# A change to a kernel

A Trainium2 kernel in raw Bass. Each change is traced through the code before it is run; then its result is given, and at the end why.

## The inputs

From the reference program:

~~~python
D_MODEL = 2048
BATCH = 1
SEQ = 256
DEPTH = 2
N_MIXERS = 2
POOL_WINDOWS = (2, 4, 8, 16)
N_POOL_GROUPS = 4
POOL_GROUP_DIM = D_MODEL // N_POOL_GROUPS
ATTN_PATTERNS = ((128, 1), (512, 4), (2048, 16))
N_ATTN_GROUPS = 3
HEAD_DIM = 128
N_SLOTS = 8
GROUP_WIDTH = N_SLOTS * HEAD_DIM
QKV_WIDTH = 3 * N_ATTN_GROUPS * GROUP_WIDTH
BLOCK = 128
N_TOTAL_HEADS = N_ATTN_GROUPS * N_SLOTS
D_FF = 4 * D_MODEL
LN_EPS = 1e-5
DEEPNORM_ALPHA = (2 * DEPTH) ** 0.25
DEEPNORM_BETA = (8 * DEPTH) ** -0.25
N_POOL_LAYERS = (DEPTH + 1) // 2
N_ATTN_LAYERS = DEPTH // 2
DEPTH_2 = 1
MIX_WIDTH = D_MODEL
SSM_WIDTH = MIX_WIDTH // 2
SSM_GROUP = 16
SSM_GROUPS = SSM_WIDTH // SSM_GROUP
SSM_STATE = 64
DT_MIN = 1e-3
DT_MAX = 1e-1
QK_NOPE_DIM = 128
QK_ROPE_DIM = 64
V_HEAD_DIM = 128
MLA_WIDTH = MIX_WIDTH - SSM_WIDTH
MLA_HEADS = MLA_WIDTH // V_HEAD_DIM
Q_LORA_RANK = D_MODEL // 4
KV_LORA_RANK = D_MODEL // 8
ROPE_THETA = 10000.0
Q_BLOCK = 128
CONV_WIDTH = 3
RMS_EPS = 1e-6
def setup_inputs(seed=0):
    out = dict(first_inputs(seed))
    for name, value in second_inputs(seed + 1).items():
        if name != "x":
            out[name + "_2"] = value
    return out
def setup_inputs(seed=0):
    import zlib
    import numpy as np
    out = dict(_drawn_inputs(seed))
    spreads = {}
    factors = {'attn_norm_w_2': 3.322,
     'ssm_lambda_re_2': 200.0,
     'ssm_lambda_im_2': 32.088,
     'ssm_log_dt_2': 35.856,
     'ssm_b_re_2': 44.576,
     'ssm_b_im_2': 45.088,
     'ssm_c_re_2': 44.448,
     'ssm_c_im_2': 44.68,
     'ssm_b_glu_2': 3.357}
    for name, (base, spread) in spreads.items():
        noise = np.random.default_rng([zlib.crc32(name.encode()), seed]).standard_normal(out[name].shape)
        drawn = base * np.exp(spread * noise) if base else spread * noise
        out[name] = __import__('jax').numpy.asarray(drawn.astype(out[name].dtype))
    for name, factor in factors.items():
        out[name] = (out[name] * factor).astype(out[name].dtype)
    return out
~~~

## The kernel

This version passes the check below. Parts that the changes do not touch are left out, as marked.

~~~python
from contextlib import ExitStack
import concourse.bass as bass
from concourse import mybir
F32 = mybir.dt.float32
F32R = mybir.dt.float32r
I32 = mybir.dt.int32
ALU = mybir.AluOpType
ACT = mybir.ActivationFunctionType
AX = mybir.AxisListType
P = 128
T = 256
D = 2048
# ... lines 13 to 16 left out
SLOTS = 4
CW = 2048
# ... lines 19 to 91 left out
W_PARTS = ((0, 0, 1), (0, 1, 2), (0, 2, 3), (0, 3, 4), (1, 0, 2), (1, 2, 4), (2, 0, 2), (2, 2, 4), (3, 0, 2), (3, 2, 4))
ENDS = [n for n, (_, _, j1) in enumerate(W_PARTS) if j1 == 4]
INNER = {n: i for i, n in enumerate(n for n in range(len(W_PARTS)) if n not in ENDS)}
# ... lines 95 to 115 left out
        self.eng, self.sem, self.n, self.it, self.per = eng, sem, 0, None, 0
# ... lines 117 to 130 left out
def build(nc, x_t, x_rows, gain_rows, weights, ssm_compact, ssm_skip, features, consts, dist_table, ssm_lam, positions, out):
    with ExitStack() as ctx:
        def sem(name):
            return ctx.enter_context(nc.semaphore(name))
# ... lines 135 to 162 left out
        raw = sb("raw", [P, SLOTS, CW])
        whi = sb("whi", [P, SLOTS, CW], F32R)
# ... lines 165 to 199 left out
        up_sum = at("up_sum", 32, [P, 2, 4, T])
        qk_t = at("qk_t", 48, [P, QK_SLOTS, 2, T])
        v_rows = at("v_rows", 56, [P, V_SLOTS, 2, HD])
        score = at("score", 64, [P, N_GROUPS, 384])
        prob_t = at("prob_t", 68.5, [P, N_GROUPS, 384])
        qk_turns = at("qk_turns", 86, [P, 2, 512])
        heads_buf = (score, prob_t)
        dist = at("dist", 73.5, [P, N_GROUPS, 384])
        b_wide = at("b_wide", 78, [P, 2, 2, STEP, 32])
        c_wide = at("c_wide", 80, [P, 2, 2, STEP + 1, 32])
        job_tmp = at("job_tmp", 82.5, [P, 2, 2, STEP + 1, 16])
        drive_out = at("drive_out", 84, [P, 2, 2, P])
        drive_turns = at("drive_turns", 36, [P, 4, STEP, 32])
        inner_out = at("inner_out", 86, [P, 2, P])
        lag_out = at("lag_out", 87, [P, 2, P])
        compact = at("compact", 88, [P, 2, 4, 16])
        b_lag = at("b_lag", 88.5, [P, 2, STEP, 32])
        c_lag = at("c_lag", 89.5, [P, 2, STEP, 32])
        state = at("state", 32, [P, 2, PAIRS, ROUND + T // STEP])
        u_step = at("u_step", 50, [P, PAIRS, T // STEP])
        mix_in = at("mix_in", 58, [P, 7, T])
        drive_tab = at("drive_tab", 65, [P, 3, 8, 2, P])
        read_tab = at("read_tab", 65, [P, 16, 3, P])
        scan_room = at("scan_room", 89, [P, 784])
        scan_tmp = scan_room[:, 0:588].rearrange("p (k n) -> p k n", k=2)
        rest_tmp = scan_room[:, 588:784].rearrange("p (k n) -> p k n", k=2)
        cq_hi = at("cq_hi", 0, [P, 4, T], F32R)
        cq_lo = at("cq_lo", 4, [P, 4, T], F32R)
        ckv_hi = at("ckv_hi", 8, [P, 2, T], F32R)
        ckv_lo = at("ckv_lo", 10, [P, 2, T], F32R)
        m_io = at("m_io", 12, [P, 2, 3, T])
        q_tmp = at("q_tmp", 12, [P, 4, T])
        kv_tmp = at("kv_tmp", 18, [P, 2, T])
        y_mix = at("y_mix", 24, [P, 8, T])
        m_prob_buf = at("m_prob_buf", 58, [P, 384])
        m_turned_buf = at("m_turned_buf", 59.5, [P, 384])
        k_rope = at("k_rope", 61, [P, 2, T])
        k_waved = at("k_waved", 64, [P, T])
        mla_out = at("mla_out", 50, [P, 8, T])
        gelu_hi = at("gelu_hi", 73, [P, 8, T], F32R)
        gelu_lo = at("gelu_lo", 81, [P, 8, T], F32R)
        gate_out = at("gate_out", 32, [P, 8, T])
        ssm_tmp = at("ssm_tmp", 40, [P, 8, T])
        ssm_hi = at("ssm_hi", 65, [P, 8, T], F32R)
        ssm_lo = at("ssm_lo", 32, [P, 8, T], F32R)
        mla_sum = at("mla_sum", 46, [P, T])
        mla_square = at("mla_square", 47, [P, T])
        v_all = [at(f"v_all{i}", k, [P, 512]) for i, k in enumerate((18, 20, 22, 63))]
        mla_std, mla_rstd = row_square, std[:, 0:2]
        mla_hi = at("mla_hi", 73, [P, 8, T], F32R)
        mla_lo = at("mla_lo", 81, [P, 8, T], F32R)
        ps = ctx.enter_context(nc.psum_tensor("ps", [P, 8, 512], F32))
        drive_dram = nc.dram_tensor("drive_tables", (PAIRS, P, 2 * P), F32, kind="Internal").ap()
        read_dram = nc.dram_tensor("read_tables", (PAIRS, P, 3 * P), F32, kind="Internal").ap()
        def half(bank, h):
            return ps[:, bank, h * T:(h + 1) * T]
        def group_ps(g):
            return block_ps((0, 1, 0, 3)[g])
        def block_ps(b):
            return ps[:, 2 * b:2 * b + 2, :].rearrange("p b (h t) -> p (b h) t", t=T)
        def wait_used(eng, q, s=SLOTS - 1):
            eng.wait_ge(chunk_used, q * SLOTS + (SLOTS + s + 1))
        def up_quad(q0, g, per):
            return q0 if isinstance(g, int) and g == 0 else g * per + (q0 - 1)
        def m_buf(slot, a, b):
            return m_io[:, slot % 2, a:b, :].rearrange("p a t -> p (a t)")
        def fcol(name, i):
            return feat[:, bass.ds(FEAT[name] + i, 1)]
        def ccol(name, a=0, n=None, rows=P):
            n = dict(CONSTS)[name] - a if n is None else n
            return const[0:rows, CONST[name] + a:CONST[name] + a + n]
        landed = [sem(f"landed{i}") for i in range(SLOTS)]
# ... lines 272 to 277 stand in the diff
        ones_ready = sem("ones_ready")
        x_hi_ready, x_lo_ready, resid_landed, resid_ready = sem("x_hi_ready"), sem("x_lo_ready"), sem("resid_landed"), sem("resid_ready")
        tail_done, tok_var, tok_std, tok_xc, tok_turned, tok_y, x_scaled, row_used = (
            sem(n) for n in ("tail_done", "tok_var", "tok_std", "tok_xc", "tok_turned", "tok_y", "x_scaled", "row_used"))
        rows_landed = {n: sem("rows_landed_" + n) for n in ("mix0", "mlp0", "mix1", "mlp1", "final")}
        rows_biased, rows_squared, first_rstd = sem("rows_biased"), sem("rows_squared"), sem("first_rstd")
        block_free, early_ready = sem("block_free"), sem("early_ready")
        final_gained, final_rstd, final_scaled = sem("final_gained"), sem("final_rstd"), sem("final_scaled")
        down_free = sem("down_free")
        up_made, up_turned, up_moved = sem("up_made"), sem("up_turned"), sem("up_moved")
        rows_made, rows_staged, rows_turned = sem("rows_made"), sem("rows_staged"), sem("rows_turned")
        hidden_ready, hidden_hi, hidden_lo = sem("hidden_ready"), sem("hidden_hi"), sem("hidden_lo")
        conv_start, conv_done, sig_ready = sem("conv_start"), sem("conv_done"), sem("sig_ready")
        pad_ready, summed, pooled, pooled_hi, pooled_lo = (sem(n) for n in ("pad_ready", "summed", "pooled", "pooled_hi", "pooled_lo"))
        y_hi, y_lo, powers_ready = sem("y_hi"), sem("y_lo"), sem("powers_ready")
        norm_sq, norm_var, norm_std, norm_y, norm_hi, norm_lo = (
            sem(n) for n in ("norm_sq", "norm_var", "norm_std", "norm_y", "norm_hi", "norm_lo"))
        qk_made, qk_turned, qk_moved, v_ready = (sem(n) for n in ("qk_made", "qk_turned", "qk_moved", "v_ready"))
        scores_done, shift_ready, exp_done, prob_ready = sem("scores_done"), sem("shift_ready"), sem("exp_done"), sem("prob_ready")
        prob_turned, turned, turned_copied, head_done, head_hi, head_lo = (
            sem(n) for n in ("prob_turned", "turned", "turned_copied", "head_done", "head_hi", "head_lo"))
        compact_landed, skip_landed, job_ready, job_turned, job_lags, job_copied, lags_copied, inner_ready, reads_stored, drive_stored, inner_stored = (
            sem(n) for n in ("compact_landed", "skip_landed", "job_ready", "job_turned", "job_lags", "job_copied", "lags_copied",
                             "inner_ready", "reads_stored", "drive_stored", "inner_stored"))
        drive_landed = [sem(f"drive_landed{i}") for i in range(3)]
        read_landed, fill_free = sem("read_landed"), sem("fill_free")
        angles_ready, trig_ready, table_ready = sem("angles_ready"), sem("trig_ready"), sem("table_ready")
        drive_done, state_copied, scan_done, scan_rest_done, y_done, y_ready = (
            sem(n) for n in ("drive_done", "state_copied", "scan_done", "scan_rest_done", "y_done", "y_ready"))
        x_tail_free, mla_sq, mla_var, mla_root = sem("x_tail_free"), sem("mla_sq"), sem("mla_var"), sem("mla_root")
        ssm_sq, ssm_var, ssm_root, ssm_high, ssm_low, y_other = (sem(n) for n in ("ssm_sq", "ssm_var", "ssm_root", "ssm_high", "ssm_low", "y_other"))
        gelu_ready, gelu_hi_ready, gelu_lo_ready, glu_sig, gated = (
            sem(n) for n in ("gelu_ready", "gelu_hi_ready", "gelu_lo_ready", "glu_sig", "gated"))
        v_made, v_copied = sem("v_made"), sem("v_copied")
        m_q, m_q_copied, m_kv_copied, k_wave_ready, rope_done, rope_ready, m_score, m_shift, m_exp, m_prob, m_turned, m_pt, m_out, m_out_copied = (
            sem(n) for n in ("m_q", "m_q_copied", "m_kv_copied", "k_wave_ready", "rope_done", "rope_ready", "m_score", "m_shift", "m_exp", "m_prob",
                             "m_turned", "m_pt", "m_out", "m_out_copied"))
        act_steps, dve_steps, pool_steps = sem("act_steps"), sem("dve_steps"), sem("pool_steps")
        source = {"q": [(block_free, 2 + BLOCK["proj"] + 3)], "kv": [(block_free, 2 + BLOCK["proj"] + 4)]}
        def norm_tmp(name):
            return {"q": q_tmp, "kv": kv_tmp}[name][:]
        def norm_ps(name):
            return half({"q": 0, "kv": 1}[name], 0)
        def down_ps(nb):
            return ps[:, 4 + 2 * (nb % 2):6 + 2 * (nb % 2), :]
        def fill_bank(kind, nb):
            n = FILL[kind, nb]
            return 0 if n == 5 else 2 if n >= 6 and n % 2 == 0 else 6
        def rows_of(a, nb):
            return a[:, :, 512 * nb:512 * nb + 512]
        def row_block(a, tt, nb):
            return a[:, tt, 512 * nb:512 * nb + 512]
        def load_x(eng, n):
            k0, k1 = X_PARTS[n]
            a, b = (k % 4 * T for k in (k0, k1 - 1))
            eng.dma_start(x_in[:, k0:k1, :], x_t[k0 // 4, :, a:b + T].rearrange("p (n t) -> p n t", t=T)).then_inc(x_landed[n], 16)
        def load_part(eng, n):
            s, j0, j1 = W_PARTS[n]
            c = slice(512 * j0, 512 * j1)
            eng.dma_start(raw[:, s, c], weights[s, :, c]).then_inc(landed[s] if n in ENDS else piece_landed[INNER[n]], 16)
        def place_squares(op, b, rows, rest):
            u = u_pad[:, b, :, PAD:PAD + T]
            for i in rows:
                for j in range(4):
                    part = pool_turns[32 * i:32 * i + 32].rearrange("p t (k q c) -> p q t k c", q=4, c=32)[:, j]
                    to = u[32 * j:32 * j + 32].rearrange("p k (t i c) -> p i t k c", t=2, c=32)[:, i]
                    ins = op(to, part, *rest)
            return ins
        block = ctx.enter_context(nc.Block())
        def scan_view(pairs):
            return state[:, :, pairs, ROUND:].rearrange("p r s (j b) -> p r s j b", b=8)
        def scan_hop(eng, step, tmp, pairs, n, prev, cur, level, m):
# ... lines 350 to 405 left out
        def _(sp):
            def load(q, s, width=CW):
                sp.wait_ge(lo_ready, q * SLOTS + (s + 1))
                sp.dma_start(raw[:, s, 0:width],
# ... lines 410 to 491 left out
        def _(act):
            step = Steps(act, act_steps)
            def hi1(q, s, width=CW):
                act.wait_ge(landed[s], q * 16 + 16)
                act.wait_ge(chunk_used, q * SLOTS + (s + 1))
                act.activation(whi[:, s, 0:width], raw[:, s, 0:width], ACT.Copy).then_inc(hi_ready, 1)
# ... lines 498 to 594 left out
                    dst = lag_out[rows].rearrange("p e (k g c) -> p e k g c", k=STEP, g=2)
                    for g in range(2):
                        ins = act.activation(dst[:, :, i:STEP, g], src[:, :, 0:STEP - i, g], ACT.Copy, scale=ccol("own")[rows, g:g + 1])
                ins.then_inc(lags_copied, 1)
                act.wait_ge(drive_stored, j * 16 + 16)
                act.wait_ge(job_turned, j + 2)
                if last:
                    ins = act.activation(drive_out[:].rearrange("p e r c -> p (e r c)"), ps[:, 2, :], ACT.Copy)
                else:
                    for i in range(4):
                        for k in range(STEP):
                            ins = act.activation(drive_out[32 * k:32 * k + 32, :, :, 32 * i:32 * i + 32].rearrange("p e r c -> p (e r) c"),
                                                 drive_turns[32 * i:32 * i + 32, :, k, :], ACT.Copy)
                ins.then_inc(job_copied, 1)
                act.wait_ge(job_copied, j + 2)
                act.dma_start(drive_dram[pairs].rearrange("e p c -> p e c"), drive_out[:].rearrange("p e r c -> p e (r c)")).then_inc(drive_stored, 16)
            def inner_store(j):
                act.wait_ge(inner_ready, j + 1)
                act.dma_start(read_dram[bass.ds(j * 2, 2), :, 2 * P:3 * P].rearrange("e p c -> p e c"), inner_out[:]).then_inc(inner_stored, 16)
            def mlp(name, tables=False):
                q0, h0 = QUAD[name], HIDDEN[name]
                n = FF // HID
                def activate(g):
                    if not (isinstance(g, int) and g == 0):
                        act.wait_ge(hidden_lo, g + h0)
                    move_up(g + UP[name], hid, up_turns, ACT.Relu)
                    act.activation(hid[:], hid[:], ACT.Square).then_inc(hidden_ready, 1)
                def split(g, last=False):
                    act.wait_ge(hidden_ready, g + (h0 + 1))
                    if not last and not (isinstance(g, int) and g == 0):
                        wait_used(act, g * 2 + q0)
                    act.activation(last_hi[:] if last else hid_hi[:], hid[:], ACT.Copy).then_inc(hidden_hi, 1)
                hi4(q0 + 1)
                activate(0)
                split(0)
                with act.Fori(0, n - 2) as g:
                    hi4(g * 2 + (q0 + 2))
                    activate(g + 1)
                    for s in range(SLOTS):
                        if tables and s == 2:
                            table_out(g)
                        hi1(g * 2 + (q0 + 3), s)
                    split(g + 1)
                    if tables:
                        inner_store(g)
                hi4(q0 + 2 * n - 2)
                activate(n - 1)
                split(n - 1, True)
                for s in range(SLOTS):
                    if tables and s == 2:
                        table_out(n - 2)
                    hi1(q0 + 2 * n - 1, s)
                if name == "mlp1":
                    act.wait_ge(landed[2], QUAD["mixer"] * 16 + 16)
                    act.activation(early_hi[:], raw[:, 2, :], ACT.Copy).then_inc(early_ready, 1)
                if tables:
                    inner_store(n - 2)
                    row_sqrt(name, 0, "ln_eps")
                    table_out(JOBS - 1, True)
                    inner_store(n - 1)
            load_x(act, 0)
            for n in (1, 3):
                load_part(act, n)
            def x_high(n):
                k0, k1 = X_PARTS[n]
                act.wait_ge(x_landed[n], 16)
                act.activation(xhi[:, k0:k1, :], x_in[:, k0:k1, :], ACT.Copy).then_inc(x_hi_ready, 1)
            def part_high(n):
                s, j0, j1 = W_PARTS[n]
                c = slice(512 * j0, 512 * j1)
                act.wait_ge(landed[s] if n in ENDS else piece_landed[INNER[n]], 16)
                act.activation(whi[:, s, c], raw[:, s, c], ACT.Copy).then_inc(hi_ready if n in ENDS else piece_hi, 1)
# ... lines 667 to 673 stand in the diff
            act.wait_ge(pad_ready, 1)
            def place_u(b):
                act.wait_ge(pool_turned, 2 * b + 2)
                place_squares(act.activation, b, range(2) if b == 3 else range(4), (ACT.Copy,)).then_inc(half_placed if b == 3 else block_free, 1)
            def pooled_high(g):
                act.wait_ge(pooled, g + 1)
                if g >= 3:
                    wait_used(act, QUAD["pool_group"], g - 3)
                act.activation(pool_hi[g % 3][:], win_a[:, :, PAD:PAD + T] if (4 - g) % 2 else win_b[:, :, PAD:PAD + T],
                               ACT.Copy).then_inc(pooled_hi, 1)
            def mixed_high(g):
                grp = 3 - g
                act.wait_ge(block_free, 2 + BLOCK["pool_group"] + g + 1)
                act.activation(xhi[:, 4 * grp:4 * grp + 4, :], u_pad[:, g, :, PAD:PAD + T], ACT.Copy).then_inc(y_hi, 1)
                hi1(QUAD["pool_out"], g)
            for s in range(3):
                hi1(1, s)
            place_u(0)
            hi1(1, 3)
            for s in range(3):
                hi1(2, s)
            pooled_high(0)
            hi1(2, 3)
            place_u(1)
            scale_resid(0)
            hi1(3, 0)
            hi1(3, 1)
            scale_resid(1)
            hi1(3, 2)
            pooled_high(1)
            hi1(3, 3)
            place_u(2)
            g0 = QUAD["pool_group"]
            hi1(g0, 0)
            hi1(g0, 1)
            hi1(g0, 2)
            pooled_high(2)
            place_u(3)
            hi1(g0, 3)
            act.wait_ge(half_placed, 1)
            act.wait_ge(block_free, 6)
            load_compact(0)
            pooled_high(3)
            mixed_high(0)
            mixed_high(1)
            mixed_high(2)
            mixed_high(3)
            act.wait_ge(lam_landed, 32)
            act.activation(par[:, 0, :], lam[:, 2, :], ACT.Exp).then_inc(trig_ready, 1)
            hi4(QUAD["pool_out"] + 1)
            act.wait_ge(angles_ready, 1)
            act.activation(par[:, 1, :], par[:, 1, :], ACT.Exp).then_inc(trig_ready, 1)
            act.wait_ge(angles_ready, 3)
            act.activation(par[:, 2, :], par[:, 2, :], ACT.Sin)
            act.activation(par[:, 3, :], par[:, 3, :], ACT.Sin).then_inc(trig_ready, 1)
            hi4(QUAD["pool_out"] + 2)
            act.wait_ge(angles_ready, 4)
            act.activation(rope_wave[:], rope_wave[:], ACT.Sin, scale=ccol("sign")).then_inc(trig_ready, 1)
            hi4(QUAD["pool_out"] + 3)
            act.wait_ge(const_landed, 16)
            act.wait_ge(feat_landed, 16)
            tail("mix0", "ln_eps", y_x, QUAD["mlp0"])
            mlp("mlp0", True)
            tail("mlp0", "ln_eps", y_x, QUAD["attn"])
            def copy_v(b):
                n, bank = 4 * VALUES[b] % V_SLOTS, 2 * (b % 2)
                wait_used(act, QUAD["attn"] + b)
                act.activation(v_rows[:, n:n + 4].rearrange("p n t d -> p t n d"), ps[:, bank:bank + 2, :].rearrange("p t (n d) -> p t n d", d=HD),
                               ACT.Copy).then_inc(v_ready, 1)
            def move_qk(b):
                i = PAIRED[b]
                n = 2 * i % QK_SLOTS
# ... lines 746 to 1105 left out
        def _(dve):
            step = Steps(dve, dve_steps)
            def lo1(q, s, width=CW):
                dve.wait_ge(hi_ready, q * SLOTS + (s + 1))
                dve.tensor_tensor(wlo[:, s, 0:width], raw[:, s, 0:width], whi[:, s, 0:width].bitcast(F32),
# ... lines 1111 to 1184 left out
            def tail(name, last, sem_, base, y, q, widths=(CW,) * 4, none=False, scale=None):
# ... lines 1186 to 1200 left out
                elif n == 2:
# ... lines 1202 to 1261 left out
                lo1(q + 1, 3)
            def add_down(q, nb):
                wait_used(dve, q, nb)
                add_rows(nb, 4 + 2 * (nb % 2), down_free, 2)
            def mlp(name, tables=False):
                q0, h0 = QUAD[name], HIDDEN[name]
                n = FF // HID
                def split(g, hi=hid_hi, lo=hid_lo):
                    dve.wait_ge(hidden_hi, g + (h0 + 1))
                    dve.tensor_tensor(lo[:], hid[:], hi[:].bitcast(F32), ALU.subtract).then_inc(hidden_lo, 1)
                def turn_job(j):
                    dve.wait_ge(job_ready, j + 1)
                    dve.wait_ge(job_copied, j + 1)
                    dve.transpose(drive_turns[:].rearrange("p a k c -> p (a k c)"), b_wide[:].rearrange("p e r k c -> p (e r k c)")).then_inc(job_turned, 1)
                u0 = UP[name]
                lo4_first(q0, up_turns, u0)
                rescale("mix" + name[-1])
                split(0)
                lo4_turn(q0 + 2, up_turns, u0 + 1, q0 + 1, 2, u0 + 1)
                if tables:
                    turn_job(0)
                lo4_add(q0 + 3, q0 + 2)
                split(1)
                with dve.Fori(1, n - 2) as g:
                    lo4_turn(g * 2 + (q0 + 2), up_turns, g + (u0 + 1), g * 2 + (q0 + 1), 0, g + (u0 + 1))
                    if tables:
                        turn_job(g)
                    lo4_add(g * 2 + (q0 + 3), g * 2 + (q0 + 2))
                    split(g + 1)
                q = q0 + 2 * n - 2
                lo4_turn(q, up_turns, u0 + n - 1, q - 1, 0, u0 + n - 1)
                add_down(q, 0)
                split(n - 1, last_hi, last_lo)
                lo1(q + 1, 0)
                for s in range(1, SLOTS):
                    if tables and s == 1:
                        turn_job(n - 2)
                    add_down(q, s)
                    lo1(q + 1, s)
            dve.sem_inc(lo_ready, SLOTS)
            dve.memset(ones[:], 1.0).then_inc(ones_ready, 1)
            dve.memset(win_a[:, :, 0:PAD], 0.0)
            dve.memset(win_b[:, :, 0:PAD], 0.0)
            dve.memset(u_pad[:, :, :, 0:PAD].rearrange("p a n t -> p (a n) t"), 0.0).then_inc(pad_ready, 1)
            def op(out_, a, b_, o):
                step(dve.tensor_tensor(out_, a, b_, o))
                step.settle()
            def reduce_angle(out_, angle, tmp, turns, quarter, right):
                def ts(o, a, s1, s2, o1, o2=ALU.bypass):
                    step(dve.tensor_scalar(o, a, s1, s2, o1, o2) if s2 is not None else dve.tensor_scalar(o, a, s1, None, o1))
                    step.settle()
                two_pi = TWO_PI
                c1 = 6.28125
                c2 = 0.0019350051879882812
                c3 = two_pi - c1 - c2
                magic = 12582912.0
                ts(tmp, angle, turns, quarter, ALU.mult, ALU.add)
                ts(tmp, tmp, magic, None, ALU.add)
                ts(tmp, tmp, magic, None, ALU.subtract)
                for n, c in enumerate((c1, c2, c3)):
                    step(dve.scalar_tensor_tensor(out=out_, in0=tmp, scalar=-c, in1=angle if n == 0 else out_, op0=ALU.mult, op1=ALU.add))
                    step.settle()
                ts(out_, out_, right, None, ALU.add)
                ts(out_, out_, 3.1415925, -3.1415925, ALU.min, ALU.max)
            def x_low_first(n):
                k0, k1 = X_PARTS[n]
                dve.wait_ge(x_hi_ready, n + 1)
                dve.tensor_tensor(xlo[:, k0:k1, :], x_in[:, k0:k1, :], xhi[:, k0:k1, :].bitcast(F32), ALU.subtract).then_inc(x_lo_ready, 1)
            def part_low(n):
                s, j0, j1 = W_PARTS[n]
                c = slice(512 * j0, 512 * j1)
# ... lines 1333 to 1339 stand in the diff
                if b:
                    dve.wait_ge(block_free, 2 + b)
                for tt in range(2):
                    if tt == 0:
                        dve.wait_ge(pool_made, b + 1)
                    else:
                        wait_used(dve, b)
                    dve.transpose(pool_turns[:, tt, :], ps[:, 2 * (b % 2) + tt, :]).then_inc(pool_turned, 1)
# ... lines 1348 to 1353 stand in the diff
                part_low(n)
            lr, li, dt = lam[:, 0, :], lam[:, 1, :], par[:, 0, :]
            lo1(1, 0)
            lo1(1, 1)
            turn_u(0)
            lo1(1, 2)
            lo1(1, 3)
            lo1(2, 0)
            a_re, na_im, z_re, nz_im, z_im = c_pow[:, 0, 1, :], c_pow[:, 2, 1, :], *(z_pow[:, i, STEP - 1, :] for i in range(3))
            n_re, den, a_im = (par[:, i, :] for i in (4, 5, 6))
            tmp = par[:, 0, :]
            def first_angles():
                dve.wait_ge(trig_ready, 1)
                op(par[:, 1, :], lr, dt, ALU.mult)
                dve.sem_inc(angles_ready, 1)
                op(par[:, 4, :], li, dt, ALU.mult)
                reduce_angle(par[:, 2, :], par[:, 4, :], par[:, 5, :], 1.0 / TWO_PI, 0.0, 0.0)
                dve.sem_inc(angles_ready, 1)
                reduce_angle(par[:, 3, :], par[:, 4, :], par[:, 5, :], 1.0 / TWO_PI, 0.25, TWO_PI / 4)
                dve.sem_inc(angles_ready, 1)
            def parameters():
                dve.wait_ge(trig_ready, 3)
                op(a_re, par[:, 1, :], par[:, 3, :], ALU.mult)
                op(a_im, par[:, 1, :], par[:, 2, :], ALU.mult)
                step(dve.tensor_scalar(n_re, a_re, 1.0, None, ALU.subtract))
                step.settle()
                op(den, lr, lr, ALU.mult)
                op(tmp, li, li, ALU.mult)
                op(den, den, tmp, ALU.add)
                op(z_re, n_re, lr, ALU.mult)
                op(tmp, a_im, li, ALU.mult)
                op(z_re, z_re, tmp, ALU.add)
                op(z_im, a_im, lr, ALU.mult)
                op(tmp, n_re, li, ALU.mult)
                op(z_im, z_im, tmp, ALU.subtract)
                step(dve.reciprocal(den, den))
                step.settle()
                op(z_re, z_re, den, ALU.mult)
                op(z_im, z_im, den, ALU.mult)
                step(dve.tensor_scalar(nz_im, z_im, -1.0, None, ALU.mult))
                step(dve.tensor_scalar(na_im, a_im, -1.0, None, ALU.mult))
                step.settle()
            rope_tmp, rope_angle = std[:], rstd[:]
            def rope_angles():
                step(dve.tensor_copy(rope_angle, pos_i))
                step.settle()
                dve.wait_ge(const_landed, 16)
                dve.wait_ge(lam_landed, 32)
                step(dve.tensor_scalar(rope_angle, rope_angle, ccol("freq"), None, ALU.mult))
                step.settle()
            def step_power(k):
                times(dve, step, tmp, c_pow[:, 0, k, :], c_pow[:, 2, k, :], c_pow[:, 0, k - 1, :], c_pow[:, 2, k - 1, :], a_re, a_im, na_im)
            def factor_power(k):
                times(dve, step, tmp, z_pow[:, 0, k, :], z_pow[:, 1, k, :], z_pow[:, 0, k + 1, :], z_pow[:, 1, k + 1, :], a_re, a_im, na_im)
            def pooled_mean(g):
                dve.wait_ge(summed, g + 1)
                res = (win_a if (4 - g) % 2 else win_b)[:, :, PAD:PAD + T]
                dve.scalar_tensor_tensor(out=res, in0=res, scalar=1.0 / POOL_WINDOWS[3 - g], in1=u_pad[:, g, :, PAD:PAD + T],
                                         op0=ALU.mult, op1=ALU.subtract).then_inc(pooled, 1)
            def pooled_low(g):
                dve.wait_ge(pooled_hi, g + 1)
                res = win_a if (4 - g) % 2 else win_b
                dve.tensor_tensor(pool_lo[g % 3][:], res[:, :, PAD:PAD + T], pool_hi[g % 3][:].bitcast(F32),
                                  ALU.subtract).then_inc(pooled_lo, 1)
            def mixed_out(g):
                grp = 3 - g
                wait_used(dve, QUAD["pool_group"], g)
                for nt in range(4):
                    ins = dve.tensor_scalar(u_pad[:, g, nt, PAD:PAD + T], group_ps(g)[:, nt, :],
                                            fcol("pool_scale", 4 * grp + nt), None, ALU.mult)
                ins.then_inc(block_free, 1)
# ... lines 1425 to 1467 left out
            for nb in range(3):
# ... lines 1469 to 1473 left out
                elif nb == 1:
# ... lines 1475 to 1659 left out
            dve.tensor_tensor(wlo[:, 2, :], raw[:, 2, :], early_hi[:].bitcast(F32), ALU.subtract).then_inc(lo_ready, 1)
# ... lines 1661 to 1913 left out
            for nb in range(4):
# ... lines 1915 to 1920 left out
                elif nb == 2:
# ... lines 1922 to 2057 left out
        def _(pe):
# ... lines 2059 to 2068 left out
            def tile(o, s, off, stride, kts, xh, xl, x_ready=None):
                for k in range(kts):
# ... lines 2071 to 2073 left out
                    ins = three(o, whi[:, s, c], wlo[:, s, c], xh[:, k, :], xl[:, k, :], k == 0, k == kts - 1)
                return ins
            def rows_first(name, q, width, between):
                def place(tt):
                    return ps[:, ROWED_IN[name] + tt, 0:width], slice(tt * P, tt * P + P)
                def high(tt, p):
# ... lines 2080 to 2082 left out
                    for j in range(4):
                        pe.matmul(o, xhi[:, 4 * p + j, t], whi[:, p, j * width:j * width + width], start=p + j == 0, stop=False)
                def low_x(tt, p):
                    o, t = place(tt)
                    pe.wait_ge(norm_lo, LO0[name] + 4 * tt + p + 1)
                    for j in range(4):
                        ins = pe.matmul(o, xlo[:, 4 * p + j, t], whi[:, p, j * width:j * width + width], start=False, stop=tt == 1 and p + j == 6)
# ... lines 2090 to 2112 left out
            def rows_mixed(name, q, width, between):
                def place(tt):
                    return ps[:, ROWED_IN[name] + tt, 0:width], slice(tt * P, tt * P + P)
                def weight(p):
                    return early_hi if p == 2 else whi[:, p]
# ... lines 2118 to 2151 left out
            def quad_tile(q, set_, s, slot, n_used, x_ready=None, order=range(DT), free=False):
                chunk(q, slot)
                o = block_ps(set_)[:, s, :]
                for n, k in enumerate(order):
# ... lines 2156 to 2158 left out
                    ins = three(o, whi[:, s, c], wlo[:, s, c], xhi[:, k, :], xlo[:, k, :], n == 0, n == DT - 1)
# ... lines 2160 to 2171 left out
            def rows_tile(o, s, tt, kts, xh, xl, first, last, j0=0):
                t = slice(tt * P, tt * P + P)
                for j, k in enumerate(kts, j0):
                    c = slice(j * 512, j * 512 + 512)
                    pe.matmul(o, xh[:, k, t], whi[:, s, c], start=first and j == 0, stop=False)
                    pe.matmul(o, xh[:, k, t], wlo[:, s, c], start=False, stop=False)
                    ins = pe.matmul(o, xl[:, k, t], whi[:, s, c], start=False, stop=last and j == 3)
# ... lines 2179 to 2194 left out
                        ins = pe.transpose(ps[:, TURNED_IN[name][tt][nb], i * P:i * P + P], src[:, tt, c], ccol("ident"))
                    ins.then_inc(tok_turned, 1)
            def down(q, u, hidden, between=None):
                pe.wait_ge(hidden_lo, hidden)
                for s in range(SLOTS):
                    if s == 2 and between is not None:
                        between()
                    chunk(q, s)
                    pe.wait_ge(down_free, u + (2 * s - 2))
                    for tt in range(2):
                        ins = rows_tile(down_ps(s)[:, tt, :], s, tt, range(4), hid_hi, hid_lo, True, True)
                    ins.then_inc(chunk_used, 1)
            def down_last(q, u, hidden, hi, lo, tables=False, between=None):
                pe.wait_ge(hidden_lo, hidden)
                for tt in range(2):
                    if tt and tables:
                        last_table()
                        table_lags(JOBS - 1)
                    for s in range(SLOTS):
                        if tt == 0:
                            chunk(q, s)
                            if s % 2 == 0:
                                pe.wait_ge(down_free, u - 2 + s)
                        else:
                            pe.wait_ge(down_free, u + s + 1)
                        rows_tile(ps[:, 4 + s, :], s, tt, range(4), hi, lo, True, True).then_inc(chunk_used if tt else tail_done, 1)
                        if tt and s == 1 and between is not None:
                            between()
            def last_table():
                pe.wait_ge(job_ready, JOBS)
                for e in range(2):
                    for r in range(2):
                        ins = pe.transpose(ps[:, 2, (2 * e + r) * P:(2 * e + r + 1) * P], b_wide[:, e, r].rearrange("p k c -> p (k c)"), ccol("ident"))
                ins.then_inc(job_turned, 1)
            def table_lags(j):
                pe.wait_ge(job_ready, j + 1)
                pe.wait_ge(lags_copied, j + 1)
                for e in range(2):
                    ins = pe.matmul(ps[:, 3, e * P:e * P + P], b_lag[:, e].rearrange("p k c -> p (k c)"),
                                    c_lag[:, e].rearrange("p k c -> p (k c)"), start=True, stop=True)
                ins.then_inc(job_lags, 1)
            def mlp(name, other, tables=False):
                q0, h0, n, u0 = QUAD[name], HIDDEN[name], FF // HID, UP[name]
                def rest(g):
                    def job():
                        pe.wait_ge(up_turned, 2 * u0 + 4)
                        table_lags(g)
                    down(g * 2 + (q0 + 2), g * 8 + UNITS[name], g + (h0 + 1), job if tables else None)
                first = "mix" + name[-1]
                def turn_other():
                    pe.wait_ge(down_free, other)
                    turn_x(first, resid, 1)
                def turn_next():
                    pe.wait_ge(job_copied, JOBS + 1)
                    pe.wait_ge(lags_copied, JOBS + 1)
                    turn_x("mlp0", resid, 0)
                rows_first(first, q0, 512, turn_other)
                up_rows(q0 + 1, 2)
                if tables:
                    pe.wait_ge(const_landed, 16)
                with pe.Fori(0, n - 2) as g:
                    rest(g)
                    up_rows(g * 2 + (q0 + 3), 0, g * 2 + (2 * u0 + 4))
                rest(n - 2)
                down_last(q0 + 2 * n - 1, UNITS[name] + 8 * (n - 1), h0 + n, last_hi, last_lo, tables, turn_next if tables else None)
            pe.wait_ge(ones_ready, 1)
            for _ in range(WARM):
                pe.matmul(half(7, 0)[:, 0:P], ones[:], ones[:], start=True, stop=True)
            for n, (s, j0, j1) in enumerate(W_PARTS):
                pieces = [(tt, j) for tt in range(2) for j in range(j0, j1)]
                if n in WITH_X:
# ... lines 2266 to 2273 stand in the diff
                    pe.wait_ge(x_lo_ready, WITH_X[n] + 1)
                for tt, j in pieces:
                    pe.matmul(ps[:, tt, :], xlo[:, 4 * s + j, tt * P:tt * P + P], whi[:, s, 512 * j:512 * j + 512], start=False, stop=False)
                if n in ENDS:
                    chunk(0, s)
                else:
                    pe.wait_ge(piece_lo, INNER[n] + 1)
                for tt, j in pieces:
                    ins = pe.matmul(ps[:, tt, :], xhi[:, 4 * s + j, tt * P:tt * P + P], wlo[:, s, 512 * j:512 * j + 512], start=False, stop=s + j == 6)
                    if tt == 0 and s + j == 6:
                        ins.then_inc(pool_made, 1)
                if n in ENDS:
                    ins.then_inc(chunk_used, 1)
            for b in range(1, 4):
                if b >= 2:
                    pe.wait_ge(pool_turned, 2 * b - 2)
                for s in range(SLOTS):
                    chunk(b, s)
                    for tt in range(2):
                        ins = rows_tile(ps[:, 2 * (b % 2) + tt, :], s, tt, range(4 * s, 4 * s + 4), xhi, xlo, s == 0, s == 3)
                        if tt == 0 and s == 3:
                            ins.then_inc(pool_made, 1)
                    ins.then_inc(chunk_used, 1)
            for g in range(4):
                b = BLOCK["pool_group"] + g
                pe.wait_ge(pooled_lo, g + 1)
                if g < 2:
                    pe.wait_ge(pool_turned, 2 * g + 6)
                elif g == 2:
                    pe.wait_ge(block_free, b + 1)
                chunk(QUAD["pool_group"], g)
                for nt in range(4):
                    ins = tile(group_ps(g)[:, nt, :], g, nt * P, 512, 4, pool_hi[g % 3], pool_lo[g % 3])
                ins.then_inc(chunk_used, 1)
            q, u = QUAD["pool_out"], UNITS["pool_out"]
            def pool_rows(n, tt, s):
                return rows_tile(down_ps(n)[:, tt, :], s, tt, range(12 - 4 * s, 16 - 4 * s), xhi, xlo, s == 0, s == 3)
            for nb in range(3):
                pe.wait_ge(down_free, u + 2 * nb - 2)
                for s in range(SLOTS):
                    chunk(q + nb, s)
                    if nb == 0:
                        pe.wait_ge(y_lo, s + 1)
                    pool_rows(nb, 0, s)
                    pool_rows(nb, 1, s).then_inc(chunk_used, 1)
            pe.wait_ge(down_free, u + 4)
            for s in range(SLOTS):
                chunk(q + 3, s)
                ins = pool_rows(3, 0, s)
            ins.then_inc(tail_done, 1)
            pe.wait_ge(block_free, 2 + BLOCK["proj"])
            pe.wait_ge(const_landed, 16)
            for s in range(SLOTS):
                pool_rows(3, 1, s).then_inc(chunk_used, 1)
                if s == 1:
                    turn_x("mix0", resid, 0)
            mlp("mlp0", u + 8, True)
            def turn_attn():
                pe.wait_ge(down_free, UNITS["mlp0"] + 128)
                turn_x("mlp0", resid, 1)
            def attn_slots(b, s0, s1):
                q, bank = QUAD["attn"] + b, 2 * (b % 2)
                if s0 == 0 and b >= 2:
                    if b - 2 in VALUES:
                        pe.wait_ge(v_ready, VALUES[b - 2] + 1)
                    else:
                        pe.wait_ge(qk_turned, 2 * PAIRED[b - 2] + 2)
                for s in range(s0, s1):
                    chunk(q, s)
                    for tt in range(2):
                        ins = rows_tile(ps[:, bank + tt, :], s, tt, range(4 * s, 4 * s + 4), xhi, xlo, s == 0, s == 3)
# ... lines 2345 to 2433 left out
            for tt in range(2):
                for s in range(SLOTS):
# ... lines 2436 to 2444 left out
                    elif s % 2:
# ... lines 2446 to 2525 left out
            def project_v():
# ... lines 2527 to 2529 left out
                for i in range(4):
# ... lines 2531 to 2534 left out
                    for k in range(2):
                        c = slice(1024 * k + 512 * nb, 1024 * k + 512 * nb + 512)
                        pe.matmul(o, ckv_hi[:, k, t], whi[:, s, c], start=k == 0, stop=False)
                        pe.matmul(o, ckv_hi[:, k, t], wlo[:, s, c], start=False, stop=False)
                        ins = pe.matmul(o, ckv_lo[:, k, t], whi[:, s, c], start=False, stop=k == 1)
# ... lines 2540 to 2585 left out
            def out_ready(kind, i):
# ... lines 2587 to 2592 left out
                elif n == 4:
                    pe.wait_ge(glu_sig, 4)
                elif i % 2 == 0 and n != 6:
# ... lines 2596 to 2598 left out
                elif i < 2:
# ... lines 2600 to 2658 left out
            for tt in range(2):
                for i in range(4, 8):
# ... lines 2661 to 2667 left out
                    elif i % 2:
# ... lines 2669 to 2808 left out
~~~

## The check

Each version is built for the chip and then run in the instruction-level simulator with its race detector on. The run must end, and the outputs must be finite and agree with the reference within bounds. A version can fail by a data race, a semaphore race, a deadlock, NaN or inf, wrong values, a read of memory that it has not written, or a refusal by the build. The simulator fills memory that was never written with NaN and refuses most reads of bytes that still belong to an earlier tile. The race detector takes semaphore waits and drains, with what follows from them, as order. Queue order serves between TensorE's matmuls and transposes, except in the row-tile case below; on another engine it does not order a compute instruction's write after an earlier compute instruction's read, whatever the distance. It also counts as data races, when nothing orders them, two engines on one PSUM bank and 32-partition quadrant, reads included; two matmuls from different row tiles of one tiling mode into one bank and quadrant; and two Pool instructions in which different Q7 cores both read or both write the same 16 partitions, the cores being counted from each operand's start partition. A wait on an engine's compute instruction covers its earlier compute instructions. Most reads of SBUF or PSUM bytes last written under another tensor's name are refused, padding included.

## Change 1, to the kernel above

~~~diff
--- before.py
+++ after.py
@@ -272,6 +272,7 @@
         hi_ready, lo_ready, chunk_used = sem("hi_ready"), sem("lo_ready"), sem("chunk_used")
         x_landed = [sem(f"x_landed{i}") for i in range(len(X_PARTS))]
         piece_landed = [sem(f"piece_landed{i}") for i in range(6)]
+        first_hi = sem("first_hi")
         piece_hi, piece_lo, pool_made, pool_turned, half_placed = (
             sem(n) for n in ("piece_hi", "piece_lo", "pool_made", "pool_turned", "half_placed"))
         const_landed, feat_landed, dist_landed, lam_landed, out_landed = sem("const_landed"), sem("feat_landed"), sem("dist_landed"), sem("lam_landed"), sem("out_landed")
@@ -667,7 +668,8 @@
             for n in range(len(W_PARTS)):
                 if n in WITH_X:
                     x_high(WITH_X[n])
-                part_high(n)
+                if n:
+                    part_high(n)
             def scale_resid(tt):
                 act.wait_ge(resid_landed, 16)
                 act.mul(resid[:, tt, :], resid[:, tt, :], ALPHA).then_inc(resid_ready, 1)
@@ -1333,7 +1335,8 @@
                 if n in ENDS:
                     dve.wait_ge(hi_ready, s + 1)
                 else:
-                    dve.wait_ge(piece_hi, INNER[n] + 1)
+                    if n:
+                        dve.wait_ge(piece_hi, INNER[n])
                 dve.tensor_tensor(wlo[:, s, c], raw[:, s, c], whi[:, s, c].bitcast(F32),
                                   ALU.subtract).then_inc(lo_ready if n in ENDS else piece_lo, 1)
             def turn_u(b):
@@ -1348,6 +1351,8 @@
                 if b == 3:
                     dve.wait_ge(pool_turned, 8)
                     place_squares(dve.tensor_copy, b, range(2, 4), ()).then_inc(block_free, 1)
+            dve.wait_ge(piece_landed[INNER[0]], 16)
+            dve.tensor_copy(whi[:, 0, 0:512], raw[:, 0, 0:512]).then_inc(first_hi, 1)
             for n in range(len(W_PARTS)):
                 if n in WITH_X:
                     x_low_first(WITH_X[n])
@@ -2266,8 +2271,10 @@
                     pe.wait_ge(x_hi_ready, WITH_X[n] + 1)
                 if n in ENDS:
                     pe.wait_ge(hi_ready, s + 1)
+                elif n == 0:
+                    pe.wait_ge(first_hi, 1)
                 else:
-                    pe.wait_ge(piece_hi, INNER[n] + 1)
+                    pe.wait_ge(piece_hi, INNER[n])
                 for tt, j in pieces:
                     pe.matmul(ps[:, tt, :], xhi[:, 4 * s + j, tt * P:tt * P + P], whi[:, s, 512 * j:512 * j + 512], start=s + j == 0, stop=False)
                 if n in WITH_X:
~~~

### Trace

1. The diff, hunk by hunk.
   - Hunk 1 adds a semaphore, `first_hi`.
   - Hunk 2: ScalarE skips `part_high(0)`. With it go the wait on `piece_landed[0]`, the write of `whi[:, 0, 0:512]` and one `piece_hi` increment.
   - Hunk 3: VectorE's `part_low` for inner pieces waits `piece_hi` at `INNER[n]` instead of `INNER[n] + 1`, and for n = 0 not at all.
   - Hunk 4: VectorE waits `piece_landed[INNER[0]]` at 16, then `tensor_copy` writes `whi[:, 0, 0:512]` from `raw[:, 0, 0:512]` and increments `first_hi`.
   - Hunk 5: TensorE waits `first_hi` at 1 for n = 0, and `piece_hi` at `INNER[n]` for the other inner pieces.

2. Hunk 1. One more semaphore, never cleared, with one increment (hunk 4) and one printed wait (hunk 5). The names listed in the printed lines come to fewer than 256 as far as they can be counted, and the Trainium skill gives 256 per NeuronCore. The exact total rests partly on omitted lines.

3. Hunk 2, the renumbering. `W_PARTS` has ten entries. `ENDS` holds those with `j1 == 4`: n = 3, 5, 7, 9. `INNER` is therefore 0→0, 1→1, 2→2, 4→3, 6→4, 8→5. ScalarE now increments `piece_hi` for n = 1, 2, 4, 6, 8, giving values 1, 2, 3, 4, 5. Waits at `INNER[n]` ask for 1 at n = 1, 2 at n = 2, 3 at n = 4 and 5 at n = 8. Each count is reached exactly by its own piece. The numbering closes on both VectorE and TensorE.

4. Is `hi_ready` disturbed by dropping `part_high(0)`? It is incremented only for n in `ENDS`, so slots 0 to 3 still bring it to 1, 2, 3, 4. Could the end piece of slot 0 have vouched for the whole slot? n = 3 covers columns 1536 to 2048 only, and VectorE and TensorE handle the pieces one by one, so columns 0:512 depend on the new copy alone.

5. Hunk 4, operands. `raw` is F32 in SBUF, `whi` is F32R in SBUF, both 128 partitions and 512 columns from partition 0. VectorE already writes the split's low parts from tensor operations, and a copy with a change of dtype is an ordinary VectorE operation. There is one SBUF tensor input, so no quadrant question arises. Bytes of `raw` come from `load_part(…, 0)`, whose semaphore is `landed[s] if n in ENDS else piece_landed[INNER[n]]`, hence `piece_landed[0]` by 16. The wait covers the whole DMA. Which queue issues load 0 is in omitted lines; only loads 1 and 3 are on ScalarE in the printed part.

6. Hunk 5. The first matmuls read `whi[:, 0, 0:512]` after `first_hi >= 1`, and `first_hi` sits on the copy itself, so its completion is what is waited for. TensorE also waits for its x part in the line above when n is in `WITH_X`. This cross-engine read closes.

7. Later overwrites. ScalarE's `hi1(1, 0)` writes `whi[:, 0, :]` after `chunk_used >= 5` and `landed[0] >= 32`. The slot-0 `chunk_used` increment comes from TensorE after `chunk(0, s)` and after `piece_lo >= 1`, which the VectorE subtraction for n = 0 raised; a wait on an engine's compute instruction covers its earlier compute instructions, so the copy is covered too. The reload of `raw[:, 0]` waits `lo_ready`, which VectorE raises after both its reads. Neither overwrite is loose.

8. Can the new wait block? VectorE now halts for piece 0 before `x_low_first(0)`. ScalarE's `x_high` waits only on `x_landed`, and `part_high(1)` on its own DMA. No printed wait of theirs needs VectorE before this point, so no cycle appears.

9. The remaining edge is inside VectorE. The copy writes `whi[:, 0, 0:512]`. Then comes the loop at n = 0: if 0 is in `WITH_X`, `x_low_first` waits `x_hi_ready`, and then `part_low(0)` issues `dve.tensor_tensor(wlo[:, s, c], raw[:, s, c], whi[:, s, c].bitcast(F32), ALU.subtract)`. For n = 0 the guard `if n:` removes the wait. Before the change, `piece_hi >= 1` from ScalarE ordered this read after the write. What orders it now?

10. Candidates for that order. `first_hi` is waited on by TensorE only; no printed VectorE line waits on it. The `x_hi_ready` wait is met by ScalarE, which waited only `x_landed`, so it carries nothing about the copy. The `piece_landed` wait stands before the copy. No drain and no `step.settle()` follows it. Elsewhere the same engine settles after dependent operations: `op` ends in `step.settle()`, and `place_squares` on VectorE waits `pool_turned >= 8`, VectorE's own increments.

11. Does queue order serve? The Trainium skill's VectorE page says the pipeline's DRAIN does not make a same-engine read-after-write safe without a semaphore, and measured stale tails of a just-written tile. It adds that one intervening VectorE operation removes the staleness; `x_low_first(0)` would probably be that operation, since TensorE's first matmul needs x chunk 0, though `WITH_X` is in an omitted line. The check, however, grants order by semaphore waits and drains and, among compute instructions, by queue only for TensorE's matmuls and transposes, except in the row-tile case. An intervening operation is neither, so write and read of the same 512 columns are unordered by that rule.

12. Weighing. Counts, operands, deadlock and the overwrites close. The unwaited read of `whi[:, 0, 0:512]` by `part_low(0)` after VectorE's own copy is present on every schedule, and it is the first thing the detector can object to. The chance left is that the detector accepts VectorE queue order for a read after a write at this distance. The forecast is a data race on `whi`.

Verdict before the run: it fails with a data race (chance of passing: 27 in 100).

### Result

The version failed with a data race.

~~~text
RaceCondition: Single-core race (core 0)
READ(whi) without proper synchronization with prior op WRITE(whi) which is DVE instruction #5, but this READ is only synchronized with DVE instructions through #0.
Prior Instruction I-3187 : DVE TensorCopy wait:S[piece_landed0]>=16 out=[dt.float32r@whi_set:[[8192, 128], [1, 512]]] in=[dt.float32@raw_set:[[8192, 128], [1, 512]]]  update:S[first_hi]++1
Current Instruction I-3190 : DVE TensorTensor out=[dt.float32r@wlo_set:[[8192, 128], [1, 512]]] in=[dt.float32@raw_set:[[8192, 128], [1, 512]], dt.float32@whi_set:[[8192, 128], [1, 512]]] op=AluOpType.subtract  update:S[piece_lo]++1
~~~

## Trying a fix

Step 9 found this fault. The message's READ, I-3190, is the n = 0 `dve.tensor_tensor` of `part_low`; its WRITE, I-3187, DVE instruction #5, is the new `dve.tensor_copy`. "Only through #0" shows that no DVE wait covers #5. A wait on `first_hi` at 1 for n = 0 supplies it.

~~~diff
--- before.py
+++ after.py
@@ -1338,4 +1338,6 @@
                     if n:
                         dve.wait_ge(piece_hi, INNER[n])
+                    else:
+                        dve.wait_ge(first_hi, 1)
                 dve.tensor_tensor(wlo[:, s, c], raw[:, s, c], whi[:, s, c].bitcast(F32),
                                   ALU.subtract).then_inc(lo_ready if n in ENDS else piece_lo, 1)
~~~

The wait stands directly before the subtraction, after the copy has been issued, so the copy's own increment of `first_hi` meets it and orders the read. `first_hi` rises once and is never lowered, so TensorE's wait at 1 still holds and no deadlock arises. The shifted `piece_hi` counts close on both engines. The remaining risk is a second fault behind this one, such as a wait elsewhere in left-out lines that relied on the old `piece_hi` total or on ScalarE having seen piece 0. Chance of passing: 88 in 100.

The patched version passed the check.

The pass confirms that waiting on the copy's own increment of `first_hi` orders the subtraction's read, and that no second fault lay behind it in the simulator; the patched version was not run on a chip. This is a cure: the copy stays on VectorE and no part of the change is given up. The same wait directly after the `dve.tensor_copy` would also serve, but would hold back whatever VectorE work stands between the two.

## Why change 1 failed

The deciding rule is the check's: semaphore waits and drains give order, and among compute instructions queue order serves only between TensorE's matmuls and transposes, except in the row-tile case. Before the change ScalarE wrote `whi[:, 0, 0:512]`, and the wait on `piece_hi` at `INNER[0] + 1`, which is 1, ordered VectorE's read after that write. After the change VectorE writes these columns itself, and no VectorE wait before `part_low(0)` covers that copy.

On a chip, the VectorE page says the DRAIN does not make a same-engine read-after-write safe, with measured stale tails, but that one intervening DVE op removes the staleness. Whether `x_low_first(0)` stands between depends on `WITH_X`, which is not printed, so harm is unclear (not run).

The trace in hindsight. The forecast of a data race on `whi` was right. Steps 9 and 10 decided it. The counts of step 3 hold: 1, 2, 3 and 5 at n = 1, 2, 4 and 8, and n = 6, which the step leaves out, waits 4. Step 12's open doubt, whether the detector accepts VectorE queue order for a read after a write, is settled by the message: it does not for this pair. Steps 2 and 5 rested partly on left-out lines (the semaphore total, the queue of load 0), as did step 11's guess about `WITH_X`. The pass of the patched version, with `first_hi` kept and the other waits unchanged, bears out the renumbering and the absence of deadlock in the simulator.

To carry over. When a producer is moved onto its consumer's own VectorE queue, check that a semaphore wait that covers the new producer, or a drain, stands between the two; without either, the check holds the read after the write to be unordered.
